# A change to a kernel

A Trainium2 kernel in Tile. Each change is traced through the code before it is run; then its result is given, and at the end why.

## The inputs

From the reference program:

~~~python
D_MODEL = 1024
BATCH = 1
SEQ = 512
DEPTH = 2
GRID_W = 64
CTX_LEN = 256
N_HEADS = 16
HEAD_DIM = D_MODEL // N_HEADS
NA_ROWS = 8
NA_COLS = 16
CONV_WIDTH = 3
FFN_HIDDEN = -(-8 * D_MODEL // (3 * 256)) * 256
EPS = 1e-6
NEG_INF = -1e30
kernel_name = "hybrid_conv_natten_prefix_dit"
_drawn_inputs = setup_inputs
def setup_inputs(seed: int = 0) -> dict:
    key = jax.random.key(seed)
    ks = jax.random.split(key, 18)
    D = D_MODEL
    n_conv = (DEPTH + 1) // 2
    n_attn = DEPTH // 2
    def nrm(k, shape):
        return jax.random.normal(k, shape, jnp.float32)
    def lin(k, shape, fan_in, gain=1.0):
        return nrm(k, shape) * (gain * fan_in ** -0.5)
    def norm_gain(k, shape):
        return 1.0 + 0.05 * nrm(k, shape)
    return {
        "x": nrm(ks[0], (BATCH, SEQ, D)),
        "c": nrm(ks[1], (BATCH, D)),
        "ctx": nrm(ks[2], (BATCH, CTX_LEN, D)),
        "c_ctx": nrm(ks[3], (D,)),
        "w_ada": lin(ks[4], (DEPTH, D, 6 * D), D, 0.5),
        "b_ada": 0.02 * nrm(ks[5], (DEPTH, 6 * D)),
        "norm_mix": norm_gain(ks[6], (DEPTH, D)),
        "norm_ffn": norm_gain(ks[7], (DEPTH, D)),
        "conv_w_in": lin(ks[8], (n_conv, D, 3 * D), D),
        "conv_w": lin(ks[9], (n_conv, CONV_WIDTH, D), CONV_WIDTH),
        "conv_w_out": lin(ks[10], (n_conv, D, D), D),
        "attn_w_qkv": lin(ks[11], (n_attn, D, 3 * D), D),
        "attn_q_norm": norm_gain(ks[12], (n_attn, HEAD_DIM)),
        "attn_k_norm": norm_gain(ks[13], (n_attn, HEAD_DIM)),
        "attn_rpb": 0.02 * nrm(ks[14], (n_attn, N_HEADS, 2 * NA_ROWS - 1, 2 * NA_COLS - 1)),
        "attn_w_out": lin(ks[15], (n_attn, D, D), D),
        "ffn_w_in": lin(ks[16], (DEPTH, D, 2 * FFN_HIDDEN), D),
        "ffn_w_out": lin(ks[17], (DEPTH, FFN_HIDDEN, D), FFN_HIDDEN),
    }
def setup_inputs(seed=0):
    import zlib
    import numpy as np
    out = dict(_drawn_inputs(seed))
    spreads = {}
    factors = {'ctx': 2.89, 'norm_ffn': 2.809, 'attn_q_norm': 8.0, 'attn_k_norm': 8.0, 'attn_rpb': 200.0}
    for name, (base, spread) in spreads.items():
        noise = np.random.default_rng([zlib.crc32(name.encode()), seed]).standard_normal(out[name].shape)
        drawn = base * np.exp(spread * noise) if base else spread * noise
        out[name] = __import__('jax').numpy.asarray(drawn.astype(out[name].dtype))
    for name, factor in factors.items():
        out[name] = (out[name] * factor).astype(out[name].dtype)
    return out
~~~

## The kernel

This version passes the check below. Parts that the changes do not touch are left out, as marked.

~~~python
from contextlib import ExitStack
import numpy as np
import concourse.bass as bass
import concourse.tile as tile
from concourse import mybir
from concourse._compat import with_exitstack
F32 = mybir.dt.float32
F32R = mybir.dt.float32r
AF = mybir.ActivationFunctionType
ALU = mybir.AluOpType
AX = mybir.AxisListType
P = 128
D = 1024
KT = D // P
NX = 512
NC = 256
NH = 16
HD = 64
HID = 2816
HT = HID // P
EPS = 1e-6
BIG = 1e30
V_BADA, V_NMIX, V_NFFN, V_CONV, V_C, V_CC, V_QN, V_KN = 0, 96, 112, 128, 152, 160, 168, 169
V_N = 170
C_ID, C_IND, C_SEL, C_MASK = 0, 128, 160, 288
MASK_AT = {0: (0, 192), 1: (192, 256), 2: (192, 256), 3: (448, 192)}
C_N = C_MASK + 640
@with_exitstack
def dit_kernel(
    ctx: ExitStack,
    tc: tile.TileContext,
    xT: bass.AP,
    ctxT: bass.AP,
    vec: bass.AP,
    cst: bass.AP,
    w_ada: bass.AP,
    conv_w_in: bass.AP,
    conv_w_out: bass.AP,
    attn_w_qkv: bass.AP,
    rpb: bass.AP,
    attn_w_out: bass.AP,
    ffn_w_in: bass.AP,
    ffn_w_out: bass.AP,
    outT: bass.AP,
):
    nc = tc.nc
    const = ctx.enter_context(tc.tile_pool(name="const", bufs=1))
    xr = ctx.enter_context(tc.tile_pool(name="xr", bufs=1))
    hx = ctx.enter_context(tc.tile_pool(name="hx", bufs=1))
    wp = ctx.enter_context(tc.tile_pool(name="wp", bufs=3))
    nrm = ctx.enter_context(tc.tile_pool(name="nrm", bufs=2))
# ... lines 52 to 55 left out
    ident = ct[:, C_ID:C_ID + P]
    ind = ct[:, C_IND:C_IND + 32]
    sel = const.tile([P, P], F32R, name="sel")
    nc.vector.tensor_copy(out=sel, in_=ct[:, C_SEL:C_SEL + P])
    ones = const.tile([P, 32], F32, name="ones")
    nc.vector.memset(ones, 1.0)
    ones2 = const.tile([P, 2, 32], F32, name="ones2")
    nc.vector.memset(ones2, 0.0)
    nc.vector.memset(ones2[:, 0, 0:1], 1.0)
    nc.vector.memset(ones2[:, 1, 1:2], 1.0)
    pick = const.tile([P, 4, P], F32, name="pick")
    nc.vector.memset(pick, 0.0)
    for j in range(4):
        nc.vector.memset(pick[32 * j:32 * j + 1, j, :], 1.0)
    cs = const.tile([P, KT, 32], F32, name="cs")
    nc.vector.memset(cs, 0.0)
    nc.scalar.activation(out=cs[:, :, 0], in_=vt[:, V_C:V_C + KT], func=AF.Silu)
# ... lines 73 to 78 stand in the diff
        nc.vector.tensor_tensor(out=wl, in0=src, in1=wh.bitcast(F32), op=ALU.subtract)
    class Stream:
        def __init__(self, items, ahead):
            self.items, self.ahead, self.i, self.done, self.blocks = items, ahead, 0, [], {}
        def _emit(self):
            key, half, src, nk = self.items[len(self.done)]
            if key not in self.blocks:
                raw = wp.tile([P, 2048], F32, name="raw", tag="raw")
                raw_v = raw[:, :nk * 256].rearrange("p (k c) -> p k c", k=nk)
                nc.sync.dma_start(out=raw_v, in_=src)
                self.blocks = {k: v for k, v in self.blocks.items() if k[0] == key[0]}
                self.blocks[key] = raw_v
            s = self.blocks[key][:, :, half * P:(half + 1) * P]
            wh = wp.tile([P, 8 * P], F32R, name="wh", tag="wh")
            wl = wp.tile([P, 8 * P], F32R, name="wl", tag="wl")
            wh_v = wh[:, :nk * P].rearrange("p (k c) -> p k c", k=nk)
            wl_v = wl[:, :nk * P].rearrange("p (k c) -> p k c", k=nk)
            split(wh_v, wl_v, s)
            self.done.append((wh_v, wl_v))
        def next(self):
            while len(self.done) < min(len(self.items), self.i + 1 + self.ahead):
                self._emit()
            w = self.done[self.i]
            self.done[self.i] = None
            self.i += 1
            return w
    def rows(w, r0, nk, c0):
        return w[r0:r0 + nk * P, c0:c0 + 256].rearrange("(k p) c -> p k c", p=P)
    def mm3(ps, w, hi, lo, nk):
        wh, wl = w
        for k in range(nk):
            nc.tensor.matmul(ps, wh[:, k, :], hi[k], start=(k == 0), stop=False)
            nc.tensor.matmul(ps, wh[:, k, :], lo[k], start=False, stop=False)
            nc.tensor.matmul(ps, wl[:, k, :], hi[k], start=False, stop=(k == nk - 1))
    def mm3s(outs, ws, hi, lo, nk):
        for k in range(nk):
            for ps, (wh, wl) in zip(outs, ws):
                nc.tensor.matmul(ps, wh[:, k, :], hi[k], start=(k == 0), stop=False)
                nc.tensor.matmul(ps, wh[:, k, :], lo[k], start=False, stop=False)
                nc.tensor.matmul(ps, wl[:, k, :], hi[k], start=False, stop=(k == nk - 1))
    class Ada:
# ... lines 120 to 126 stand in the diff
                nc.sync.dma_start(out=raw, in_=w_ada[0, k * P:(k + 1) * P, 0:2048])
                if k == 0:
                    self.ps = self.psum.tile([P, 512], F32, name="ada_ps", tag="ada", bufs=1)
                for j in range(4):
                    nc.tensor.matmul(
                        self.ps[32 * j:32 * j + 32, :], cs[:, k, :], raw[:, j * 512:(j + 1) * 512],
                        start=(k == 0), stop=(k == KT - 1))
                yield k
            self.finish(0, 0)
        def step(self, n=1):
            for _ in range(n):
                if self.pos < len(self.steps):
                    self._step(*self.steps[self.pos])
                    self.pos += 1
        def _step(self, i, q, half):
            raw = wp.tile([P, 2048], F32, name="raw", tag="raw")
            raw = raw.rearrange("p (k c) -> p k c", k=4)
            nc.sync.dma_start(out=raw, in_=w_ada[i, half * 512:(half + 1) * 512, q * 512:(q + 1) * 512].rearrange(
# ... lines 145 to 151 stand in the diff
                    w = cs[:, k, c:c + 1]
                    acc = self.acc[c]
                    if c == 0:
                        if k == 0:
                            nc.vector.tensor_scalar(out=acc, in0=raw[:, kk, :], scalar1=w, scalar2=None, op0=ALU.mult)
                        else:
                            nc.vector.scalar_tensor_tensor(out=acc, in0=raw[:, kk, :], scalar=w, in1=acc,
                                                           op0=ALU.mult, op1=ALU.add)
# ... lines 160 to 175 stand in the diff
        def finish(self, i, g):
            row = nrm.tile([P, 512], F32, name="row", tag="row", bufs=1)
            nc.vector.tensor_copy(out=row, in_=self.ps)
            tp = self.psum.tile([P, 512], F32, name="ada_tp", tag="ada", bufs=1)
            for s in range(4):
                nc.tensor.transpose(out=tp[:, s * P:(s + 1) * P], in_=row[:, s * P:(s + 1) * P], identity=ident)
            tv = tp.rearrange("p (s j m) -> p j s m", s=4, j=4)
            ba = vt[:, V_BADA + i * 48 + g * 16:V_BADA + i * 48 + g * 16 + 16].rearrange("p (j s) -> p j s", j=4)
            for cond in range(2 if i == 0 or g == 0 else 1):
                nc.vector.tensor_tensor(
                    out=mod[i][:, cond, g * 16:g * 16 + 16].rearrange("p (j s) -> p j s", j=4),
                    in0=tv[:, :, :, cond], in1=ba, op=ALU.add)
            if g == 1:
                return
            which = 0 if g == 0 else 1
            base = V_NMIX if which == 0 else V_NFFN
            at = 8 if which == 0 else 32
            gt = const.tile([P, 2, KT], F32, name=f"gain{i}{which}")
            for cond in range(2 if i == 0 or g == 0 else 1):
                nc.vector.scalar_tensor_tensor(
                    out=gt[:, cond, :], in0=mod[i][:, cond, at:at + KT], scalar=1.0,
                    in1=vt[:, base + i * KT:base + (i + 1) * KT], op0=ALU.add, op1=ALU.mult)
            gains[(i, which)] = gt
    def modv(i, cond, which, f):
        return mod[i][:, cond, which * 8 + f:which * 8 + f + 1]
    class Sum:
        def __init__(self, g, n):
            self.n = n
            self.a = nrm.tile([P, n], F32, name=f"acc{g}", tag=f"acc{g}", bufs=1)
            self.b = None
        def add(self, src, f, eng):
            if f == 0:
                nc.scalar.activation(out=self.a, in_=src, func=AF.Square)
                return
            sq = nrm.tile([P, NX], F32, name="sq", tag="sq")[:, :self.n]
            nc.scalar.activation(out=sq, in_=src, func=AF.Square)
            if f < KT - 1:
                eng.tensor_tensor(out=self.a, in0=self.a, in1=sq, op=ALU.add)
            else:
                self.b = sq
    def norm(psum, tag, src, acc, i, which, cond, n):
        ch = n // 4
        st = psum.tile([P, 512], F32, name="st", tag=tag)
        for j in range(4):
            for p, part in enumerate((acc.a, acc.b)):
                nc.tensor.matmul(st[32 * j:32 * j + 32, 0:ch], ones, part[:, j * ch:(j + 1) * ch],
                                 start=(p == 0), stop=(p == 1))
        v = nrm.tile([P, P], F32, name="v", tag="v", bufs=1)[:, :ch]
        y = nrm.tile([P, P], F32, name="y", tag="y", bufs=1)[:, :ch]
        nc.vector.tensor_scalar(out=v, in0=st[:, 0:ch], scalar1=1.0 / D, scalar2=EPS, op0=ALU.mult, op1=ALU.add)
        rsqrt(v, y)
        bc = psum.tile([P, 512], F32, name="bc", tag=tag)
        for j in range(4):
            nc.tensor.matmul(bc[:, j * ch:(j + 1) * ch], pick[:, j, :], y, start=True, stop=True)
        g = gains[(i, which)]
        his, los = [], []
        nm = "x" if cond == 0 else "c"
        for f in range(KT):
            t = nrm.tile([P, NX], F32, name="t", tag="t")[:, :n]
            hi = hx.tile([P, n], F32R, name=f"h{nm}h{f}", tag=f"h{nm}h{f}")
            lo = hx.tile([P, n], F32R, name=f"h{nm}l{f}", tag=f"h{nm}l{f}")
            sh = modv(i, cond, 3 * which, f)
            nc.vector.scalar_tensor_tensor(out=t, in0=src[f], scalar=g[:, cond, f:f + 1], in1=bc[:, :n],
                                           op0=ALU.mult, op1=ALU.mult)
            nc.scalar.activation(out=hi, in_=t, func=AF.Identity, bias=sh)
            nc.vector.scalar_tensor_tensor(out=lo, in0=t, scalar=sh, in1=hi.bitcast(F32),
                                           op0=ALU.add, op1=ALU.subtract)
            his.append(hi)
            los.append(lo)
        return his, los
# ... lines 246 to 251 stand in the diff
    def residual(psum, stream, i, gate, parts, nk, srcs, accs, tail, after_x=None):
        order = []
        for f in range(KT):
            order.append((f, 0))
            if len(parts) == 2 and f < KT - tail:
                order.append((f, 1))
        if len(parts) == 2:
            order += [(f, 1) for f in range(KT - tail, KT)]
        ws = {}
        for f, g in order:
            if f not in ws:
                ws[f] = stream.next()
            tiles, cond, n = parts[g]
            hi, lo = srcs[g]
            ps = psum.tile([P, 512], F32, name="ps", tag="mm")
            mm3(ps[:, :n], ws[f], hi, lo, nk)
            nc.vector.scalar_tensor_tensor(out=tiles[f], in0=ps[:, :n], scalar=modv(i, cond, gate, f),
                                           in1=tiles[f], op0=ALU.mult, op1=ALU.add)
            if accs is not None:
                accs[g].add(tiles[f], f, nc.gpsimd)
            if f == KT - 1 and g == 0 and after_x is not None:
                after_x()
    def new_accs(parts):
# ... lines 275 to 287 stand in the diff
        items, t0 = [], 0
        for ci, n_t in enumerate(chunks):
            for pr in range(n_t // 2):
                c = (t0 + 2 * pr) * P
                kg, ku = ((ci, pr), "g"), ((ci, pr), "u")
                for half in range(2):
                    items.append((kg, half, rows(w_in, 0, KT, c), KT))
                    items.append((ku, half, rows(w_in, 0, KT, HID + c), KT))
            for fp in range(KT // 2):
                for half in range(2):
                    items.append((((ci, "o", fp), ""), half, rows(w_out, t0 * P, n_t, fp * 256), n_t))
            t0 += n_t
        st = Stream(items, 1)
        for ci, n_t in enumerate(chunks):
            srcs = [([], []) for _ in parts]
            for tt in range(n_t):
                wg, wu = st.next(), st.next()
                for g, (tiles, cond, n) in enumerate(parts):
                    hi, lo = hs(g)
                    pg = psum.tile([P, 512], F32, name="ps", tag="mm")
                    pu = psum.tile([P, 512], F32, name="ps", tag="mm")
                    mm3s([pg[:, :n], pu[:, :n]], [wg, wu], hi, lo, KT)
                    sg = tmp.tile([P, NX], F32, name="sg", tag="ta")[:, :n]
                    nc.scalar.activation(out=sg, in_=pg[:, :n], func=AF.Silu)
                    nc.vector.tensor_tensor(out=sg, in0=pu[:, :n], in1=sg, op=ALU.mult)
                    ah = ap_.tile([P, n], F32R, name=f"ah{g}", tag=f"ah{g}")
                    al = ap_.tile([P, n], F32R, name=f"al{g}", tag=f"al{g}")
                    split(ah, al, sg)
# ... lines 316 to 327 stand in the diff
        ada = Ada(psum, tmp)
        parts = [(x_t, 0, NX), (c_t, 1, NC)]
        accs = new_accs(parts)
        for k in ada.first():
            if k == 2:
                for f in range(KT):
                    nc.sync.dma_start(out=x_t[f], in_=xT[f * P:(f + 1) * P, :])
        for f in range(KT):
            nc.scalar.dma_start(out=c_t[f], in_=ctxT[f * P:(f + 1) * P, :])
        for f in range(KT):
            accs[0].add(x_t[f], f, nc.vector)
        for f in range(KT):
            accs[1].add(c_t[f], f, nc.gpsimd)
        hs = Normed(psum, parts, accs, 0, 0)
        items = []
        w_in = conv_w_in[0]
        for pr in range(KT // 2):
            for half in range(2):
                for part in (1, 2, 0):
                    items.append(((pr, part), half, rows(w_in, 0, KT, part * D + pr * 256), KT))
        for pr in range(KT // 2):
            for half in range(2):
                items.append((("o", pr), half, rows(conv_w_out[0], 0, KT, pr * 256), KT))
# ... lines 351 to 353 left out
        for f in range(KT):
            wc, wu, wb = st.next(), st.next(), st.next()
            for g, (tiles, cond, n) in enumerate(parts):
                pad = 8 if g == 0 else 1
                hi, lo = hs(g)
                pc, pu, pb = [psum.tile([P, 512], F32, name="ps", tag="mm") for _ in range(3)]
                mm3s([pc[:, :n], pu[:, :n], pb[:, :n]], [wc, wu, wb], hi, lo, KT)
                cg = tmp.tile([P, NX], F32, name="cg", tag="ta")[:, :n]
                nc.scalar.copy(out=cg, in_=pc[:, :n])
                z = tmp.tile([P, NX + 16], F32, name="z", tag="tb")[:, :n + 2 * pad]
                nc.vector.tensor_tensor(out=z[:, pad:pad + n], in0=pu[:, :n], in1=cg, op=ALU.mult)
# ... lines 365 to 367 left out
                    nc.gpsimd.tensor_copy(out=z[:, 1:8], in_=z[:, pad + n - 8:pad + n - 1])
                    nc.gpsimd.tensor_copy(out=z[:, pad + n:pad + n + 7], in_=z[:, pad + 1:pad + 8])
                wv = [vt[:, V_CONV + j * KT + f:V_CONV + j * KT + f + 1] for j in range(3)]
                a = tmp.tile([P, NX], F32, name="a", tag="ta")[:, :n]
                nc.vector.tensor_scalar(out=a, in0=z[:, pad:pad + n], scalar1=wv[1], scalar2=None, op0=ALU.mult)
                nc.vector.scalar_tensor_tensor(out=a, in0=z[:, 0:n], scalar=wv[0], in1=a, op0=ALU.mult, op1=ALU.add)
                nc.vector.scalar_tensor_tensor(out=a, in0=z[:, 2 * pad:2 * pad + n], scalar=wv[2], in1=a,
                                               op0=ALU.mult, op1=ALU.add)
                nc.vector.tensor_tensor(out=a, in0=pb[:, :n], in1=a, op=ALU.mult)
                ah = ap0.tile([P, n], F32R, name=f"ah{g}", tag=f"ah{g}")
                al = ap0.tile([P, n], F32R, name=f"al{g}", tag=f"al{g}")
                split(ah, al, a)
                srcs[g][0].append(ah)
# ... lines 381 to 395 stand in the diff
        pa = l1.enter_context(tc.tile_pool(name="pa", bufs=2))
        po = l1.enter_context(tc.tile_pool(name="po", bufs=1))
        psum = l1.enter_context(tc.tile_pool(name="ps1", bufs=3, space=bass.MemoryType.PSUM))
        g8 = po.tile([P, 1], F32, name="g8")
        nc.vector.tensor_scalar(out=g8, in0=vt[:, V_QN:V_QN + 1], scalar1=-(HD ** -0.5), scalar2=None, op0=ALU.mult)
        kn = vt[:, V_KN:V_KN + 1]
        sqc = nrm.tile([P, NX], F32, name="sqc", tag="acc0", bufs=1)
        nc.vector.memset(sqc, 0.0)
        w = attn_w_qkv[0]
        items = []
        for pr in range(KT // 2):
            for half in range(2):
                for part in range(3):
                    items.append(((pr, part), half, rows(w, 0, KT, part * D + pr * 256), KT))
        for pr in range(KT // 2):
# ... lines 411 to 460 stand in the diff
            nk = NC + NX
            for a in range(2):
                own, oth = slice(64 * a, 64 * a + 64), slice(64 - 64 * a, 128 - 64 * a)
                nc.scalar.copy(out=qs[a][own], in_=q_sb[own])
                nc.vector.tensor_tensor(out=qs[a][oth], in0=q_sb[own], in1=qs[a][own].bitcast(F32), op=ALU.subtract)
# ... lines 466 to 540 stand in the diff
            split(h, l, o_t[f])
            oh.append(h)
            ol.append(l)
        accs = new_accs(parts)
        residual(psum, st, 1, 2, parts, KT, [(oh, ol)], accs, 0)
    with ExitStack() as l2:
        tmp = l2.enter_context(tc.tile_pool(name="tmp2", bufs=3))
        ap2 = l2.enter_context(tc.tile_pool(name="ap2", bufs=10))
        psum = l2.enter_context(tc.tile_pool(name="ps2", bufs=8, space=bass.MemoryType.PSUM))
        hs = Normed(psum, parts, accs, 1, 1)
        swiglu(psum, tmp, ap2, 1, parts, hs, (8, 8, 6), None)
        for f in range(KT):
            nc.scalar.dma_start(out=outT[f * P:(f + 1) * P, :], in_=x_t[f])
def _const_table():
# ... lines 555 to 562 left out
    for b, (m0, ln) in MASK_AT.items():
        kc = np.arange(ln) // 8 + max(0, 16 * b - 8)
        start = np.clip(qc + 16 * b - 8, 0, 48)[:, None]
        ok = (kc[None] >= start) & (kc[None] < start + 16)
        t[:, C_MASK + m0:C_MASK + m0 + ln] = np.where(ok, 0.0, BIG)
# ... lines 568 to 570 left out
def kernel(x, c, ctx, c_ctx, w_ada, b_ada, norm_mix, norm_ffn, conv_w_in, conv_w, conv_w_out,
# ... lines 572 to 576 left out
    xT = f(x)[0].reshape(8, 64, D).transpose(2, 1, 0).reshape(D, NX)
    vec = np.concatenate([
        _feat(f(b_ada)), _feat(f(norm_mix)), _feat(f(norm_ffn)), _feat(f(conv_w)), _feat(f(c)), _feat(f(c_ctx)),
        np.tile(f(attn_q_norm)[0], 2)[:, None], np.tile(f(attn_k_norm)[0], 2)[:, None]], axis=1)
# ... lines 581 to 588 left out
    arrays, args = {}, []
    for name, a in ins.items():
        a = np.ascontiguousarray(a)
        arrays[f"in_{name}_dram"] = a
        args.append(nc.dram_tensor(f"in_{name}_dram", a.shape, mybir.dt.from_np(a.dtype), kind="ExternalInput").ap())
    args.append(nc.dram_tensor("out_0_dram", (D, NX), F32, kind="ExternalOutput").ap())
    with _tile.TileContext(nc, schedule_with_timeline_sim=True) as tc:
        dit_kernel(tc, *args)
    r = _run(nc, [arrays], core_ids=[0])
    o = r.results[0]["out_0_dram"]
    return np.ascontiguousarray(o.reshape(D, 64, 8).transpose(2, 1, 0).reshape(1, NX, D))
~~~

## The check

Each version is built for the chip and then run in the instruction-level simulator with its race detector on. The run must end, and the outputs must be finite and agree with the reference within bounds. A version can fail by a data race, a semaphore race, a deadlock, NaN or inf, wrong values, a read of memory that it has not written, or a refusal by the build. The simulator fills memory that was never written with NaN and refuses most reads of bytes that still belong to an earlier tile. Tile gives a tile its slot at its first write; tiles of one tag take their slots in the order in which the code first writes them, while other ready work may be reordered; a deadlock over slots is found when the kernel is built.

## Change 1, to the kernel above

~~~diff
--- before.py
+++ after.py
@@ -73,6 +73,8 @@
     nc.scalar.activation(out=cs[:, :, 1], in_=vt[:, V_CC:V_CC + KT], func=AF.Silu)
     mod = [const.tile([P, 2, 48], F32, name=f"mod{i}") for i in range(2)]
     gains = {}
+    cc = [xr.tile([P, NX], F32, name=f"c{f}", tag=f"o{f}") for f in range(KT // 2)]
+    c_t = [cc[f % 4][:, f // 4 * NC:(f // 4 + 1) * NC] for f in range(KT)]
     x_t = [xr.tile([P, NX], F32, name=f"x{f}") for f in range(KT)]
     def split(wh, wl, src):
         nc.scalar.copy(out=wh, in_=src)
@@ -120,7 +122,7 @@
         def __init__(self, psum, pool):
             self.psum, self.pool = psum, pool
             self.steps = [(i, q, half) for i in range(2) for q in range(4 if i == 0 else 0, 12) for half in range(2)]
-            self.pos = 0
+            self.pos, self.todo = 0, None
         def first(self):
             for k in range(KT):
                 raw = wp.tile([P, 2048], F32, name="raw", tag="raw")
@@ -145,7 +147,7 @@
                 "(k p) c -> p k c", p=P))
             both = i == 0 or q < 4
             if half == 0:
-                self.acc = [self.pool.tile([P, 512], F32, name=f"aa{c}", tag=f"aa{c}", bufs=1) for c in range(1 + both)]
+                self.acc = [self.pool.tile([P, 512], F32, name=f"aa{c}", tag=f"aa{c}", bufs=2) for c in range(1 + both)]
             for kk in range(4):
                 k = half * 4 + kk
                 for c in range(1 + both):
@@ -160,16 +162,23 @@
                     elif k == 0:
                         nc.scalar.activation(out=acc, in_=raw[:, kk, :], func=AF.Copy, scale=w)
                     else:
-                        pr = self.pool.tile([P, 512], F32, name="pr", tag="pr", bufs=2)
+                        pr = nrm.tile([P, 512], F32, name="pr", tag="t")
                         nc.scalar.activation(out=pr, in_=raw[:, kk, :], func=AF.Copy, scale=w)
                         nc.gpsimd.tensor_tensor(out=acc, in0=acc, in1=pr, op=ALU.add)
             if half == 0:
                 return
+            self.flush()
+            self.todo = (i, q, both, self.acc)
+        def flush(self):
+            if self.todo is None:
+                return
+            i, q, both, accs = self.todo
+            self.todo = None
             j = q % 4
             if j == 0:
                 self.ps = self.psum.tile([P, 512], F32, name="ada_ps", tag="ada", bufs=1)
             for c in range(1 + both):
-                nc.tensor.matmul(self.ps[32 * j:32 * j + 32, :], ones2[:, c, :], self.acc[c],
+                nc.tensor.matmul(self.ps[32 * j:32 * j + 32, :], ones2[:, c, :], accs[c],
                                  start=(c == 0), stop=(c == both))
             if j == 3:
                 self.finish(i, q // 4)
@@ -246,6 +255,11 @@
     def rsqrt(v, y):
         nc.scalar.activation(out=y, in_=v, func=AF.Sqrt)
         nc.vector.reciprocal(out=y, in_=y)
+        newton(v, y)
+    def load_set(i):
+        nc.scalar.add_instruction(mybir.InstLoadActFuncSet(
+            name=nc.get_next_instruction_name(), engine=mybir.EngineType.Activation, act_func_set_id=i))
+    def newton(v, y):
         nc.vector.tensor_tensor(out=v, in0=v, in1=y, op=ALU.mult)
         nc.vector.scalar_tensor_tensor(out=v, in0=v, scalar=-0.5, in1=y, op0=ALU.mult, op1=ALU.mult)
         nc.vector.scalar_tensor_tensor(out=y, in0=v, scalar=1.5, in1=y, op0=ALU.add, op1=ALU.mult)
@@ -275,13 +289,13 @@
         return [Sum(g, n) for g, (_, _, n) in enumerate(parts)]
     class Normed:
         def __init__(self, psum, parts, accs, i, which):
-            self.args = (psum, parts, accs, i, which)
+            self.psum, self.args = psum, (parts, accs, i, which)
             self.h = {}
         def __call__(self, g):
             if g not in self.h:
-                psum, parts, accs, i, which = self.args
+                parts, accs, i, which = self.args
                 t, cond, n = parts[g]
-                self.h[g] = norm(psum, "mm", t, accs[g], i, which, cond, n)
+                self.h[g] = norm(self.psum, "mm", t, accs[g], i, which, cond, n)
             return self.h[g]
     def swiglu(psum, tmp, ap_, i, parts, hs, chunks, ada, accs=None, after_x=None):
         w_in, w_out = ffn_w_in[i], ffn_w_out[i]
@@ -316,12 +330,10 @@
                     srcs[g][0].append(ah)
                     srcs[g][1].append(al)
                 if ada is not None:
-                    ada.step()
+                    ada.step(1 + (ci == 0))
             last = ci == len(chunks) - 1
             residual(psum, st, i, 5, parts, n_t, srcs, accs if last else None, 2, after_x if last else None)
     with ExitStack() as l0:
-        cr = l0.enter_context(tc.tile_pool(name="cr", bufs=1))
-        c_t = [cr.tile([P, NC], F32, name=f"c{f}") for f in range(KT)]
         tmp = l0.enter_context(tc.tile_pool(name="tmp0", bufs=2))
         ap0 = l0.enter_context(tc.tile_pool(name="ap0", bufs=8))
         psum = l0.enter_context(tc.tile_pool(name="ps0", bufs=7, space=bass.MemoryType.PSUM))
@@ -381,15 +393,15 @@
                 srcs[g][1].append(al)
             ada.step(2)
         accs = new_accs(parts)
+        ada.flush()
         hs = Normed(psum, parts, accs, 0, 1)
         residual(psum, st, 0, 2, parts, KT, srcs, accs, 2, lambda: hs(0))
         accs = new_accs(parts)
         hs1 = Normed(psum, parts, accs, 1, 0)
         def after():
-            ada.step(48)
+            ada.flush()
             hs1(0)
         swiglu(psum, tmp, ap0, 0, parts, hs, (6, 8, 8), ada, accs, after)
-        hs1(1)
     parts = [(x_t, 0, NX)]
     NK = NC + NX + 64
     with ExitStack() as l1:
@@ -411,50 +423,88 @@
             for half in range(2):
                 items.append(((("o", pr), ""), half, rows(attn_w_out[0], 0, KT, pr * 256), KT))
         st = Stream(items, 1)
-        (xh, xl), (ch, cl) = hs1(0), hs1(1)
-        o_t = [po.tile([P, NX], F32, name=f"o{f}") for f in range(KT)]
+        load_set(6)
+        hs1.psum = psum
         def project(pr):
+            r = {}
             wq, wk, wv = st.next(), st.next(), st.next()
+            q_sb = pa.tile([P, NX], F32, name="q_sb", tag="q_sb", bufs=1)
+            k_sb = pa.tile([P, NC + NX], F32, name="k_sb", tag="k_sb", bufs=1)
+            v_sb = pa.tile([P, NC + NX], F32, name="v_sb", tag="v_sb", bufs=1)
+            r.update(q_sb=q_sb, k_sb=k_sb, v_sb=v_sb)
             bias = pa.tile([P, 2, 256], F32, name="bias", tag="bias", bufs=1)
             nc.scalar.dma_start(out=bias, in_=rpb[2 * pr:2 * pr + 2].rearrange("h q k -> q h k"))
+            xh, xl = hs1(0)
+            def take(ps, n, dst, gain, sq):
+                if sq is None:
+                    nc.scalar.copy(out=dst, in_=ps[:, :n])
+                    return
+                nc.scalar.activation(out=sq[:, :n], in_=ps[:, :n], func=AF.Square)
+                nc.scalar.activation(out=dst, in_=ps[:, :n], func=AF.Copy, scale=gain)
+            sq_q = nrm.tile([P, NX], F32, name="sq", tag="sq")
+            sq_k = nrm.tile([P, NX], F32, name="sq", tag="sq")
+            jobs = [(wq, NX, q_sb, g8, sq_q), (wk, NX, k_sb[:, NC:], kn, sq_k), (wv, NX, v_sb[:, NC:], None, None)]
+            if pr == 0:
+                pss = [psum.tile([P, 512], F32, name="ps", tag="mm") for _ in range(3)]
+                mm3s(pss, [wq, wk, wv], xh, xl, KT)
+                for ps, (_, n, dst, gain, sq) in zip(pss, jobs):
+                    take(ps, n, dst, gain, sq)
+                yield r
+            else:
+                for wt, n, dst, gain, sq in jobs:
+                    ps = psum.tile([P, 512], F32, name="ps", tag="mm")
+                    mm3(ps, wt, xh, xl, KT)
+                    take(ps, n, dst, gain, sq)
+                    yield r
+            ch, cl = hs1(1)
+            for wt, n, dst, gain, sq in ((wk, NC, k_sb[:, :NC], kn, sqc), (wv, NC, v_sb[:, :NC], None, None)):
+                ps = psum.tile([P, 512], F32, name="ps", tag="mm")
+                mm3(ps[:, :n], wt, ch, cl, KT)
+                take(ps, n, dst, gain, sq)
+                yield r
+            stt = psum.tile([P, 512], F32, name="stt", tag="mm")
+            for row, sq in ((0, sq_q), (32, sq_k), (64, sqc)):
+                nc.tensor.matmul(stt[row:row + 32, :], ind, sq, start=True, stop=True)
+            v = nrm.tile([P, 512], F32, name="rv", tag="row", bufs=1)[0:96]
+            nc.vector.tensor_scalar(out=v, in0=stt[0:96, :], scalar1=1.0 / HD, scalar2=EPS, op0=ALU.mult, op1=ALU.add)
+            r["v"] = v
             nb = pa.tile([P, 2, 640], F32, name="nb", tag="nb", bufs=1)
             for a in range(2):
                 for b, lo in ((0, 64), (1, 0), (3, 0)):
                     m0, ln = MASK_AT[b]
                     nc.gpsimd.tensor_tensor(out=nb[:, a, m0:m0 + ln], in0=ct[:, C_MASK + m0:C_MASK + m0 + ln],
                                             in1=bias[:, a, lo:lo + ln], op=ALU.subtract)
-            q_sb = pa.tile([P, NX], F32, name="q_sb", tag="q_sb", bufs=1)
-            k_sb = pa.tile([P, NC + NX], F32, name="k_sb", tag="k_sb", bufs=1)
-            v_sb = pa.tile([P, NC + NX], F32, name="v_sb", tag="v_sb", bufs=1)
-            stt = psum.tile([P, 512], F32, name="stt", tag="mm")
-            def one(wt, hi, lo, n, dst, gain, sq, row):
-                ps = psum.tile([P, 512], F32, name="ps", tag="mm")
-                mm3(ps[:, :n], wt, hi, lo, KT)
-                if sq is None:
-                    nc.scalar.copy(out=dst, in_=ps[:, :n])
-                    return
-                nc.scalar.activation(out=sq[:, :n], in_=ps[:, :n], func=AF.Square)
-                nc.scalar.activation(out=dst, in_=ps[:, :n], func=AF.Copy, scale=gain)
-                nc.tensor.matmul(stt[row:row + 32, :], ind, sq, start=True, stop=True)
-            sq_q = nrm.tile([P, NX], F32, name="sq", tag="sq")
-            sq_k = nrm.tile([P, NX], F32, name="sq", tag="sq")
-            one(wq, xh, xl, NX, q_sb, g8, sq_q, 0)
-            one(wk, xh, xl, NX, k_sb[:, NC:], kn, sq_k, 32)
-            one(wk, ch, cl, NC, k_sb[:, :NC], kn, sqc, 64)
-            one(wv, xh, xl, NX, v_sb[:, NC:], None, None, 0)
-            one(wv, ch, cl, NC, v_sb[:, :NC], None, None, 0)
-            v = nrm.tile([P, 512], F32, name="rv", tag="row", bufs=1)[0:96]
+            r["nb"] = nb
+        def operands(r):
+            q_sb, k_sb, v_sb, v = r["q_sb"], r["k_sb"], r["v_sb"], r["v"]
             y = nrm.tile([P, 512], F32, name="ry", tag="t")[0:96]
-            nc.vector.tensor_scalar(out=v, in0=stt[0:96, :], scalar1=1.0 / HD, scalar2=EPS, op0=ALU.mult, op1=ALU.add)
-            rsqrt(v, y)
+            nc.scalar.activation(out=y, in_=v, func=AF.Ln)
+            nc.scalar.activation(out=y, in_=y, func=AF.Exp, scale=-0.5)
+            newton(v, y)
             yh = nrm.tile([P, 512], F32R, name="yh", tag="row", bufs=1)[0:96]
             yl = nrm.tile([P, 512], F32R, name="yl", tag="t")[0:96]
             split(yh, yl, y)
+            vv = pa.tile([P, 6, P], F32, name="vv", tag="vv")
+            t1 = psum.tile([P, 512], F32, name="t1", tag="mm")
+            vx = v_sb[:, NC:]
+            edge = nrm.tile([P, P], F32, name="edge", tag="v", bufs=1)
+            nc.gpsimd.tensor_copy(out=edge[:, 0:64], in_=vx[:, 0:64])
+            nc.gpsimd.tensor_copy(out=edge[:, 64:128], in_=vx[:, NX - 64:NX])
+            for s in range(3):
+                nc.tensor.transpose(out=t1[:, s * P:(s + 1) * P], in_=vx[:, 64 + s * P:64 + (s + 1) * P], identity=ident)
+            nc.tensor.transpose(out=t1[:, 3 * P:4 * P], in_=edge, identity=ident)
+            nc.scalar.copy(out=vv[:, 0:4, :].rearrange("p a b -> p (a b)"), in_=t1)
+            t2 = psum.tile([P, 512], F32, name="t2", tag="mm")
+            for s in range(2):
+                nc.tensor.transpose(out=t2[:, s * P:(s + 1) * P], in_=v_sb[:, s * P:(s + 1) * P], identity=ident)
+            nc.vector.tensor_copy(out=vv[:, 4:6, :].rearrange("p a b -> p (a b)"), in_=t2[:, 0:2 * P])
+            yield
             for row, n, dst in ((0, NX, q_sb), (32, NX, k_sb[:, NC:]), (64, NC, k_sb[:, :NC])):
                 bc = psum.tile([P, 512], F32, name="bc", tag="mm")
                 nc.tensor.matmul(bc[:, :n], sel[row:row + 32, :], yh[row:row + 32, :n], start=True, stop=False)
                 nc.tensor.matmul(bc[:, :n], sel[row:row + 32, :], yl[row:row + 32, :n], start=False, stop=True)
                 nc.vector.tensor_tensor(out=dst, in0=dst, in1=bc[:, :n], op=ALU.mult)
+            yield
             qs = [pa.tile([P, NX], F32R, name=f"qs{a}", tag=f"qs{a}") for a in range(2)]
             kh = [pa.tile([P, NK], F32R, name=f"kh{a}", tag=f"kh{a}") for a in range(2)]
             kl = pa.tile([P, NK], F32R, name="kl", tag="kl")
@@ -466,75 +516,97 @@
                 nc.scalar.copy(out=kh[a][own, :nk], in_=k_sb[own])
                 nc.gpsimd.tensor_copy(out=kh[a][oth, :nk], in_=k_sb[own])
                 nc.vector.tensor_tensor(out=kl[own, :nk], in0=k_sb[own], in1=kh[a][own, :nk].bitcast(F32), op=ALU.subtract)
-                nc.vector.memset(kh[a][:, nk:].bitcast(F32), 0.0)
-            nc.vector.memset(kl[:, nk:].bitcast(F32), 0.0)
-            vv = pa.tile([P, 6, P], F32, name="vv", tag="vv")
-            t1 = psum.tile([P, 512], F32, name="t1", tag="mm")
-            t2 = psum.tile([P, 512], F32, name="t2", tag="mm")
-            vx = v_sb[:, NC:]
-            edge = nrm.tile([P, P], F32, name="edge", tag="v", bufs=1)
-            nc.gpsimd.tensor_copy(out=edge[:, 0:64], in_=vx[:, 0:64])
-            nc.gpsimd.tensor_copy(out=edge[:, 64:128], in_=vx[:, NX - 64:NX])
-            for s in range(3):
-                nc.tensor.transpose(out=t1[:, s * P:(s + 1) * P], in_=vx[:, 64 + s * P:64 + (s + 1) * P], identity=ident)
-            nc.tensor.transpose(out=t1[:, 3 * P:4 * P], in_=edge, identity=ident)
-            for s in range(2):
-                nc.tensor.transpose(out=t2[:, s * P:(s + 1) * P], in_=v_sb[:, s * P:(s + 1) * P], identity=ident)
-            nc.scalar.copy(out=vv[:, 0:4, :].rearrange("p a b -> p (a b)"), in_=t1)
-            nc.vector.tensor_copy(out=vv[:, 4:6, :].rearrange("p a b -> p (a b)"), in_=t2[:, 0:2 * P])
-            return qs, kh, kl, vv, nb
-        def attend(pr, ops):
-            qs, kh, kl, vv, nb = ops
-            for b in range(4):
-                op_ = psum.tile([P, 512], F32, name="op", tag="op", bufs=1)
-                w0 = NC + max(0, P * b - 64)
-                m0, ln = MASK_AT[b]
-                tot = NC + ln
-                for a in range(2):
-                    own = slice(64 * a, 64 * a + 64)
-                    s = psum.tile([P, 512], F32, name="s", tag="s", bufs=2)
-                    bs = slice(b * P, (b + 1) * P)
-                    def keys(t):
-                        return bass.AP(tensor=t.tensor, offset=t.offset, ap=[t.ap[0], [w0, 2], [1, 256]])
-                    nc.tensor.matmul(s, qs[a][:, bs], keys(kh[a]), start=True, stop=False)
-                    nc.tensor.matmul(s, qs[a][own, bs], keys(kl[own]), start=False, stop=True)
-                    mn = pa.tile([P, 4], F32, name="mn", tag="mn", bufs=4)
-                    nc.vector.tensor_reduce(out=mn[:, 0:1], in_=s[:, 0:NC], op=ALU.min, axis=AX.X)
-                    nc.vector.tensor_tensor_reduce(out=s[:, NC:tot], in0=s[:, NC:tot], in1=nb[:, a, m0:m0 + ln],
-                                                   scale=1.0, scalar=mn[:, 0:1], op0=ALU.add, op1=ALU.min,
-                                                   accum_out=mn[:, 1:2])
-                    pt = pa.tile([P, 512], F32, name="pt", tag="pt")
-                    nc.scalar.activation(out=pt[:, :tot], in_=s[:, :tot], func=AF.Exp, scale=-1.0, bias=mn[:, 1:2],
-                                         accum_out=mn[:, 2:3])
-                    nc.vector.reciprocal(out=mn[:, 3:4], in_=mn[:, 2:3])
-                    nc.vector.tensor_scalar(out=pt[:, :tot], in0=pt[:, :tot], scalar1=mn[:, 3:4], scalar2=None,
-                                            op0=ALU.mult)
-                    tp = psum.tile([P, 512], F32, name="tp", tag="tp", bufs=2)
-                    tps = pa.tile([P, 512], F32, name="tps", tag="tps")
-                    if b == 0:
-                        tl = [(0, 0, P, 4), (P, 0, P, 5), (NC, 0, 64, 3), (NC + 64, 0, P, 0)]
-                    elif b == 3:
-                        tl = [(0, 0, P, 4), (P, 0, P, 5), (NC, 0, P, 2), (NC + 64, 64, P, 3)]
-                    else:
-                        tl = [(0, 0, P, 4), (P, 0, P, 5), (NC, 0, P, b - 1), (NC + P, 0, P, b)]
-                    for j, (c0, p0, p1, vi) in enumerate(tl):
-                        nc.tensor.transpose(out=tp[0:p1, j * P:(j + 1) * P], in_=pt[:, c0:c0 + p1], identity=ident)
-                    if b == 0:
-                        nc.scalar.copy(out=tps[:, 0:2 * P], in_=tp[:, 0:2 * P])
-                        nc.scalar.copy(out=tps[0:64, 2 * P:3 * P], in_=tp[0:64, 2 * P:3 * P])
-                        nc.scalar.copy(out=tps[:, 3 * P:4 * P], in_=tp[:, 3 * P:4 * P])
-                    else:
-                        nc.scalar.copy(out=tps, in_=tp)
-                    for j, (c0, p0, p1, vi) in enumerate(tl):
-                        nc.tensor.matmul(op_[own, 0:P], vv[p0:p1, vi, own], tps[p0:p1, j * P:(j + 1) * P],
-                                         start=(j == 0), stop=(j == 3))
-                nc.vector.tensor_copy(out=o_t[pr][:, b * P:(b + 1) * P], in_=op_[:, 0:P])
-        ops = project(0)
+                nc.gpsimd.memset(kh[a][:, nk:].bitcast(F32), 0.0)
+            nc.gpsimd.memset(kl[:, nk:].bitcast(F32), 0.0)
+            r["ops"] = (qs, kh, kl, vv, r["nb"])
+        def keys(t, w0):
+            return bass.AP(tensor=t.tensor, offset=t.offset, ap=[t.ap[0], [w0, 2], [1, 256]])
+        def scores(r, b, a):
+            qs, kh, kl, vv, nb = r["ops"]
+            w0 = NC + max(0, P * b - 64)
+            m0, ln = MASK_AT[b]
+            tot = NC + ln
+            own = slice(64 * a, 64 * a + 64)
+            bs = slice(b * P, (b + 1) * P)
+            s = psum.tile([P, 512], F32, name="s", tag="s", bufs=2)
+            nc.tensor.matmul(s, qs[a][:, bs], keys(kh[a], w0), start=True, stop=False)
+            nc.tensor.matmul(s, qs[a][own, bs], keys(kl[own], w0), start=False, stop=True)
+            mn = pa.tile([P, 4], F32, name="mn", tag="mn", bufs=4)
+            nc.vector.tensor_reduce(out=mn[:, 0:1], in_=s[:, 0:NC], op=ALU.min, axis=AX.X)
+            nc.vector.tensor_tensor_reduce(out=s[:, NC:tot], in0=s[:, NC:tot], in1=nb[:, a, m0:m0 + ln],
+                                           scale=1.0, scalar=mn[:, 0:1], op0=ALU.add, op1=ALU.min,
+                                           accum_out=mn[:, 1:2])
+            pt = pa.tile([P, 512], F32, name="pt", tag="pt")
+            nc.scalar.activation(out=pt[:, :tot], in_=s[:, :tot], func=AF.Exp, scale=-1.0, bias=mn[:, 1:2],
+                                 accum_out=mn[:, 2:3])
+            nc.vector.reciprocal(out=mn[:, 3:4], in_=mn[:, 2:3])
+            nc.vector.tensor_scalar(out=pt[:, :tot], in0=pt[:, :tot], scalar1=mn[:, 3:4], scalar2=None, op0=ALU.mult)
+            return pt
+        def mean(r, b, a, pt, op_):
+            vv = r["ops"][3]
+            own = slice(64 * a, 64 * a + 64)
+            tp = psum.tile([P, 512], F32, name="tp", tag="tp", bufs=2)
+            tps = pa.tile([P, 512], F32, name="tps", tag="tps")
+            if b == 0:
+                tl = [(0, 0, P, 4), (P, 0, P, 5), (NC + 64, 0, P, 0), (NC, 0, 64, 3)]
+            elif b == 3:
+                tl = [(0, 0, P, 4), (P, 0, P, 5), (NC, 0, P, 2), (NC + 64, 64, P, 3)]
+            else:
+                tl = [(0, 0, P, 4), (P, 0, P, 5), (NC, 0, P, b - 1), (NC + P, 0, P, b)]
+            for j, (c0, p0, p1, vi) in enumerate(tl):
+                nc.tensor.transpose(out=tp[0:p1, j * P:(j + 1) * P], in_=pt[:, c0:c0 + p1], identity=ident)
+            if b == 0:
+                nc.scalar.copy(out=tps[:, 0:3 * P], in_=tp[:, 0:3 * P])
+                nc.scalar.copy(out=tps[0:64, 3 * P:4 * P], in_=tp[0:64, 3 * P:4 * P])
+            else:
+                nc.scalar.copy(out=tps, in_=tp)
+            for j, (c0, p0, p1, vi) in enumerate(tl):
+                nc.tensor.matmul(op_[own, 0:P], vv[p0:p1, vi, own], tps[p0:p1, j * P:(j + 1) * P],
+                                 start=(j == 0), stop=(j == 3))
+        def drain(gen):
+            out = None
+            for out in gen:
+                pass
+            return out
+        oh, ol = [], []
+        r = drain(project(0))
+        o_t = [(xr if f < 4 else po).tile([P, NX], F32, name=f"o{f}", tag=f"o{f}") for f in range(KT)]
+        drain(operands(r))
+        nxt = drain(project(1))
         for pr in range(KT):
-            nxt = project(pr + 1) if pr + 1 < KT else None
-            attend(pr, ops)
-            ops = nxt
-        oh, ol = [], []
+            side = []
+            if pr + 1 < KT:
+                side.append(operands(nxt))
+            if pr + 2 < KT:
+                side.append(project(pr + 2))
+            cur, after = r, None
+            def fill():
+                nonlocal after
+                while side:
+                    try:
+                        v = next(side[0])
+                        if v is not None:
+                            after = v
+                        return
+                    except StopIteration:
+                        side.pop(0)
+            units = [(b, a) for b in range(4) for a in range(2)]
+            pts = {}
+            op_ = None
+            for u in range(len(units) + 1):
+                if u < len(units):
+                    pts[u] = scores(cur, *units[u])
+                if u > 0:
+                    b, a = units[u - 1]
+                    if a == 0:
+                        op_ = psum.tile([P, 512], F32, name="op", tag="op", bufs=1)
+                    mean(cur, b, a, pts.pop(u - 1), op_)
+                    if a == 1:
+                        nc.vector.tensor_copy(out=o_t[pr][:, b * P:(b + 1) * P], in_=op_[:, 0:P])
+                fill()
+            while side:
+                fill()
+            r, nxt = nxt, after
         for f in range(KT):
             h = hx.tile([P, NX], F32R, name=f"hxh{f}", tag=f"hxh{f}")
             l = hx.tile([P, NX], F32R, name=f"hxl{f}", tag=f"hxl{f}")
~~~

### Trace

1. Hunks in order.
   - `c_t` becomes halves of four `xr` tiles with tags `o0`..`o3`. Pool `cr` goes.
   - `Ada` gains `todo` and `flush`. `aa` goes to bufs=2, and `pr` moves to `nrm` tag `t`.
   - `rsqrt` is cut into `newton`, and `load_set` appears.
   - `Normed.psum` can be replaced; `ada.step` takes 2 while `ci == 0`; flushes are added; `hs1(1)` leaves l0.
   - `project` and `operands` become generators with Ln/Exp, later `nb` and `stt`, and gpsimd memsets.
   - `attend` becomes `scores` and `mean`, with block 0's key pieces reordered.
   - The head loop is pipelined, and `o_t` is shared between `xr` and `po`.

2. Indices of `c_t`: `cc[f % 4][:, f // 4 * NC:...]` puts f=0 in tile 0 columns 0..255 and f=4 in tile 0 columns 256..511; f=7 takes tile 3 columns 256..511. Eight disjoint halves result. The eight loads on `nc.scalar` write them before the first Sum reads.

3. Could `o_t[0..3]` overwrite live context values? They share tags `o0`..`o3`, bufs=1. The last reader of `c_t` is the norm in `hs1(1)`, now reached in `project(0)` at `ch, cl = hs1(1)`. `o_t` is built after `drain(project(0))` and first written by the copy from `op_`. That write waits for the release of `cc`, all of whose accessors come earlier in the code. Closed.

4. Space. In l0, `cr` loses 8 x 1 KiB and `xr` gains 4 x 2 KiB; `aa` gains 4 KiB and `pr` in `tmp0` loses 4 KiB, so the sum is unchanged. In l1 `xr` has 8 KiB more and `po` 8 KiB less. l2 grows by 8 KiB, but its `ap2` is 10 x 4 = 40 KiB plus `ta` 6 KiB, against l0's `ap0` 8 x 6 = 48 KiB plus `tmp0` of about 16 KiB. l2 stays below l0, which fits.

5. Ada counts. The steps are 16 for i=0 (q 4..11) and 24 for i=1, 40 in all. Convolution runs 8 x 2 = 16. The added `ada.flush()` emits the pending (0, 11), so `finish(0, 2)` sets `gains[(0, 1)]` before `hs(0)`. In swiglu the first chunk makes 6 x 2 = 12 steps and the others 8 + 8 = 16, so 28 are offered for 24. `after` flushes (1, 11) and `finish(1, 2)` runs. With `both` false, `stop=(c==both)` is true at c=0, so that one matmul closes its group.

6. `aa` slots: q's accumulator lives until the flush at q+1's half 1, beside q+1's own. That is two live tiles for bufs=2; q+2 first writes after that flush in code order. `ps` and `tp` in tag `ada` still alternate: `finish` reads `ps` into `row` before `tp` is written. `pr` in tag `t` is written on ScalarE and consumed by the next gpsimd add, so it never outlives its turn. `finish` also uses tag `row`, but only in l0.

7. Does moving `hs1(1)` break tag `sq`, bufs 2? In the last l0 residual the order with tail 2 ends (6,0), (7,0), (6,1), (7,1). The `sq` tiles are therefore x7 (`accs[0].b`), c6, c7 (`accs[1].b`). x7 is released by `hs1(0)` in `after_x`. c7 stays live. In `project(0)`, `sq_q` takes c6's slot, while `sq_k` needs the slot of c7, which is read only by the norm emitted later. Is this a cycle?

8. Following it: the `st` matmuls of that norm need `acc.a`, `acc.b` and one `mm` slot. The three `pss` tiles fill all three `mm` slots. `pss[0]` is freed by the Square into `sq_q` and the Copy into `q_sb`, neither of which needs `sq_k`. `st` then takes that slot, its matmuls read c7, c7 is released, and `sq_k` can be written. ScalarE's blocked Square precedes nothing that `st` requires. Other ready work may be reordered, so PE reaches `st`. There is no cycle, though this is the tightest spot. Had `st` needed the second freed `mm` slot, it would have closed into a deadlock.

9. The rest of that norm uses `v` and `y` (free), `bc` in `mm`, and tag `t`. `hs1.psum = psum` makes it allocate in `ps1`, since `ps0` is closed. `self.args` still holds the two-part list, so `parts[1]` exists. `sqc` on tag `acc0` waits for `accs[0].a`, last read by `hs1(0)`.

10. PSUM in l1: `mm` 3, `op` 1, `s` 2, `tp` 2 total eight banks. `stt`, `t1`, `t2` and `bc` are each consumed before another yield, so no generator parks a bank.

11. Pipeline, pr=0: project(0), operands(0) and project(1) are drained; then `side = [operands(1), project(2)]`. `fill` exhausts operands(1) before project(2) starts, so single-buffer `q_sb`, `k_sb`, `v_sb` have their last reader earlier in code. `rv` and `yh`, both tag `row` bufs=1, go v(1), yh(1), v(2): `newton` finishes with v before `split` writes yh. `while side: fill()` exhausts what remains, so `r["v"]`, `r["nb"]` and `r["ops"]` are set after the last yields. At pr=6 only operands(7) remains; at pr=7 `side` is empty and `r["ops"]` exists.

12. `nb` has bufs=1 and nb(1) is emitted before scores(0) read nb(0). Does it block its own release? nb(1) waits on eight scores of head pair 0, needing only operands(0). bias(2) waits for nb(1), and nb(2) waits for scores(1). scores(1) needs operands(1) and nb(1), nothing of project(2). operands(1)'s gpsimd copies are independent of nb(1) and may pass it. Closed.

13. `qs`, `kh`, `kl`, `vv` have two slots: pair pr in use, pr+1 being made; pair pr+2 is emitted after pr's last scores and means. `pt` has two: `scores(u)` then `mean(u-1)`. `op_` is remade only at a=0, after the copy of the former block was emitted.

14. Block 0 in `mean`: j=2 takes pt columns 320..447 with `vv` 0, keys 64..191. j=3 takes 256..319 with `vv` 3 rows 0..63, which `edge[:, 0:64]` filled with keys 0..63. The copies cover 0..383 on all rows and 384..511 on rows 0..63, exactly what is read. No unwritten PSUM is touched.

15. Ln/Exp: `v` is mean square plus EPS, positive in all 96 rows, since `sqc` columns 256..511 stay zero. `exp(-0.5 ln v)` is a reciprocal root, and `newton` shrinks a relative error e to about 1.5 e squared. The Trainium skill's page on activation LUTs gives exp errors up to 165 ULP, so the step repairs them.

16. `load_set(6)` carries no tensor operands. The same page says that a set has both exp and ln, and that a back-end pass puts a load before activations that need one; which set is number 6 is not printed. Sqrt in `hs1(1)` after it rests on that pass. The gpsimd memsets target SBUF through `bitcast(F32)`, legal for that engine.

17. Weighing: no fault was found. The riskiest access is `sq_k`, whose slot belongs to `accs[1].b`; `take` on `pss[0]` frees the bank that lets the `st` matmul read it. A smaller doubt is the hand-built table load. The forecast is that the version passes.

Verdict before the run: it passes the check (chance of passing: 77 in 100).

### Result

The version passed the check.

## Why change 1 passed

A near version was refused by the build:

~~~text
AssertionError: assertion failed: !self.released
  line 568, in drain: for out in gen:
  line 459, in project: ch, cl = hs1(1)
  line 296, in __call__: self.h[g] = norm(psum, "mm", t, accs[g], i, which, cond, n)
  line 225, in norm: st = psum.tile([P, 512], F32, name="st", tag=tag)
~~~

From that version to this one (the hunks that bear on the fault; 2 others are left out):

~~~diff
--- before.py
+++ after.py
@@ -74,4 +74,6 @@
     mod = [const.tile([P, 2, 48], F32, name=f"mod{i}") for i in range(2)]
     gains = {}
+    cc = [xr.tile([P, NX], F32, name=f"c{f}", tag=f"o{f}") for f in range(KT // 2)]
+    c_t = [cc[f % 4][:, f // 4 * NC:(f // 4 + 1) * NC] for f in range(KT)]
     x_t = [xr.tile([P, NX], F32, name=f"x{f}") for f in range(KT)]
     def split(wh, wl, src):
@@ -288,11 +290,11 @@
     class Normed:
         def __init__(self, psum, parts, accs, i, which):
-            self.args = (psum, parts, accs, i, which)
+            self.psum, self.args = psum, (parts, accs, i, which)
             self.h = {}
         def __call__(self, g):
             if g not in self.h:
-                psum, parts, accs, i, which = self.args
+                parts, accs, i, which = self.args
                 t, cond, n = parts[g]
-                self.h[g] = norm(psum, "mm", t, accs[g], i, which, cond, n)
+                self.h[g] = norm(self.psum, "mm", t, accs[g], i, which, cond, n)
             return self.h[g]
     def swiglu(psum, tmp, ap_, i, parts, hs, chunks, ada, accs=None, after_x=None):
@@ -329,10 +331,8 @@
                     srcs[g][1].append(al)
                 if ada is not None:
-                    ada.step()
+                    ada.step(1 + (ci == 0))
             last = ci == len(chunks) - 1
             residual(psum, st, i, 5, parts, n_t, srcs, accs if last else None, 2, after_x if last else None)
     with ExitStack() as l0:
-        cr = l0.enter_context(tc.tile_pool(name="cr", bufs=1))
-        c_t = [cr.tile([P, NC], F32, name=f"c{f}") for f in range(KT)]
         tmp = l0.enter_context(tc.tile_pool(name="tmp0", bufs=2))
         ap0 = l0.enter_context(tc.tile_pool(name="ap0", bufs=8))
@@ -425,5 +425,5 @@
         st = Stream(items, 1)
         load_set(6)
-        o_t = [po.tile([P, NX], F32, name=f"o{f}") for f in range(KT)]
+        hs1.psum = psum
         def project(pr):
             r = {}
~~~

`project(0)` runs inside l1 and calls `ch, cl = hs1(1)`, so `norm` for the context runs after l0's `ExitStack` has closed `ps0`. Two lines keep this legal: `hs1.psum = psum`, and `self.h[g] = norm(self.psum, "mm", t, accs[g], i, which, cond, n)`, which reads the pool at the call. `st` and `bc` then come from `ps1`.

In the near version `self.args` still held the pool given at construction, and `hs1(1)` already stood in `project`. The message shows the refusal: `assertion failed: !self.released` at `st = psum.tile(...)` under `hs1(1)`. `hs1(0)` did not trip it, because `after()` had called it inside l0 and `self.h` kept the result. The rule, from the message, is that a pool that has been released gives no further tile.

The same move needs the context data to outlive l0. The near version still took `c_t` from `cr`, an l0 pool; here they are halves of tiles in `xr`, which stays open. What `cr` would have done once `ps0` was corrected is not run.

The tightest slot also holds. `sq_k` waits for c7, the context's `acc.b`; `take` on `pss[0]` needs only `sq_q`, so it frees the `mm` bank in which `st` reads c7. Nothing here was run on a chip.

The trace in hindsight. The forecast was right. Step 9 decided it: `hs1.psum = psum` makes it "allocate in `ps1`, since `ps0` is closed", the fault the near version shows. Steps 2 and 3 cover the context tiles' lifetime; steps 7 and 8 close the `sq` cycle. Recounted: 16 + 24 = 40 steps, 28 offered for 24, eight PSUM banks, 48 KiB for `ap0` against 40 KiB for `ap2`. One sentence was too strong: step 8 says that a need for the second freed `mm` slot would have closed into a deadlock, but `take` on `pss[2]` is a plain copy into `v_sb` that needs no `sq` tile, so as other ready work it could free a second bank. 

The build settles the slot doubts in steps 7, 8 and 12 and the space in step 4. The simulator pass settles block 0's piece order and the rsqrt's accuracy for these inputs. Step 16 rested on a guess: which set is number 6 is not printed, and the pass does not settle the table load on a chip.

To carry over. When a lazily evaluated call moves past the close of the scope in which its object was built, check every pool that the object captured, and the pools of the tiles it will read, for being still open at the call. A memoized earlier call can hide the stale one.
